# A change to a kernel

A Trainium2 kernel in raw Bass. Each change is traced through the code before it is run; then its result is given, and at the end why.

## The inputs

From the reference program:

~~~python
D_MODEL = 1024
BATCH = 1
SEQ = 256
DEPTH = 2
GRID_W = 64
CTX_LEN = 256
CHUNK = 128
A_GROUPS = 4
A_W = D_MODEL // 2
A_GROUP_DIM = A_W // A_GROUPS
B_HEAD_DIM = 64
B_W = D_MODEL // 2
B_HEADS = B_W // B_HEAD_DIM
WIN_H = 8
WIN_W = 16
MIX_IN = 2 * A_W + 3 * B_W
MIX_OUT = A_W + B_W
CONV_K = 31
CONV_W = D_MODEL
FFN = 4 * D_MODEL
N_EVEN = (DEPTH + 1) // 2
N_ODD = DEPTH // 2
EPS = 1e-6
NEG = -1e30
DEPTH_2 = 1
HEAD_DIM = 64
MOBA_HEADS = 8
DSA_HEADS = 8
N_HEADS = MOBA_HEADS + DSA_HEADS
MIX_WIDTH = N_HEADS * HEAD_DIM
MOBA_WIDTH = MOBA_HEADS * HEAD_DIM
DSA_WIDTH = DSA_HEADS * HEAD_DIM
MOBA_BLOCK = 256
MOBA_TOPK = 3
IDX_HEADS = 4
IDX_DIM = 64
DSA_TOPK_MAX = 256
N_BUCKETS = 32
MAX_DISTANCE = 4096
PEER_HEADS = 8
PEER_NKEYS = 128
PEER_EXPERTS = PEER_NKEYS * PEER_NKEYS
PEER_DKEY = 256
PEER_TOPK = 16
Q_CHUNK = 128
T_CHUNK = 128
PROJ_WIDTH = 3 * MOBA_WIDTH + 3 * DSA_WIDTH + IDX_HEADS * IDX_DIM + IDX_DIM + IDX_HEADS
_drawn_inputs = setup_inputs
def setup_inputs(seed=0):
    out = dict(first_inputs(seed))
    for name, value in second_inputs(seed + 1).items():
        if name != "x":
            out[name + "_2"] = value
    return out
def setup_inputs(seed=0):
    import zlib
    import numpy as np
    out = dict(_drawn_inputs(seed))
    spreads = {}
    factors = {'ln_v_g': 5.24,
     'b_sp': 2.967,
     'rpb': 8.0,
     'b_pw1': 8.0,
     'b_dw': 6.36,
     'ln_c_g': 4.646,
     'ln_c_b': 8.0,
     'b_pw2': 7.309,
     'b_ada_2': 3.113,
     'norm_attn_2': 6.692,
     'norm_ffn_2': 6.301,
     'norm_final_2': 2.798}
    for name, (base, spread) in spreads.items():
        noise = np.random.default_rng([zlib.crc32(name.encode()), seed]).standard_normal(out[name].shape)
        drawn = base * np.exp(spread * noise) if base else spread * noise
        out[name] = __import__('jax').numpy.asarray(drawn.astype(out[name].dtype))
    for name, factor in factors.items():
        out[name] = (out[name] * factor).astype(out[name].dtype)
    return out
~~~

## The kernel

This version passes the check below. Parts that the changes do not touch are left out, as marked.

~~~python
from contextlib import ExitStack
import concourse.bass as bass
from concourse import mybir
F32 = mybir.dt.float32
F32R = mybir.dt.float32r
U32 = mybir.dt.uint32
ALU = mybir.AluOpType
ACT = mybir.ActivationFunctionType
AX = mybir.AxisListType
NEG = -1e30
GONE = -3e38
EPS = 1e-6
COLS = [("c", 8), ("cc", 8), ("bm0", 48), ("bm1", 48), ("bm2", 48), ("ng", 32), ("lng", 4),
        ("bpw1", 16), ("wdw", 248), ("bdw", 8), ("lcg", 8), ("lcb", 8), ("bpw2", 8), ("na", 8), ("nf", 8), ("fg", 8)]
class Steps:
    def __init__(self, sem, names):
        self.sem, self.n = sem, 0
        self.at = {name: i + 1 for i, name in enumerate(names)}
        assert len(self.at) == len(names)
    def __getitem__(self, name):
        return self.sem, self.at[name]
    def then_inc(self, ins, name):
        self.n += 1
        assert self.at[name] == self.n, (name, self.at[name], self.n)
        ins.then_inc(self.sem, 1)
# ... lines 26 to 28 left out
    def wait_ge(self, sem, value):
        if self.met.get(sem.name, 0) < value:
            self.eng.wait_ge(sem, value)
            self.met[sem.name] = value
    def then_inc(self, ins):
        ins.then_inc(self.own, 1)
        self.n += 1
    def wait_own(self):
        self.wait_ge(self.own, self.n)
def weight_units():
# ... lines 39 to 41 left out
    out += [("w_out", half, "down", i) for half in range(2) for i in range(4)]
    blocks = []
    for l in range(2):
        for s in range(9):
            blocks += [(f"ff1_{l}", s, "rows")] if s < 8 else []
            blocks += [(f"ff2_{l}", s - 1, "down")] if s else []
# ... lines 48 to 54 left out
def program(nc, A, out):
    es = ExitStack()
    with es:
        def sb(name, shape, dt=F32):
            return es.enter_context(nc.sbuf_tensor(name, shape, dt))
        def sem(name):
            return es.enter_context(nc.semaphore(name))
        te, ve, se, ge, sp = nc.tensor, nc.vector, nc.scalar, nc.gpsimd, nc.sync
        pe, dv, ac = Front(te), Front(ve, sem("own_dve")), Front(se, sem("own_act"))
# ... lines 64 to 77 left out
        onesn = sb("onesn", [128, 128])
# ... lines 79 to 96 left out
        ps = [es.enter_context(nc.psum_tensor(f"ps{i}", [128, 512], F32)) for i in range(8)]
# ... lines 98 to 162 left out
        for name, b, kind, u in units:
# ... lines 164 to 168 left out
            elif name == "w_out":
# ... lines 170 to 180 left out
            used.append(new[-1])
        row_at = {name: i for i, name in enumerate(row_tiles)}
        def row_bank(name):
            return ps[row_at[name] % 2]
        def emptied_by(name):
            w, b, u = name[:3] if len(name) > 2 else (name[0], 0, 0)
            if w == "iw" or w in ("w_out", "w_out2"):
                return "V"
            if w == "wq":
                return "A"
            if (w, b) == ("w_in", 0):
                return "AV"[u % 2]
            if (w, b) in (("w_in", 1), ("w_in2", 6)) or w in ("ff1_0", "ff1_1", "pw2"):
                return "VA"[w != "w_in2" or u != 1]
            if w == "pw1":
                return "AV"[u % 2]
            if len(name) == 4 and (w, b) in (("w_in", 3),):
                return "AV"[name[3]]
            if len(name) == 4 and (w, b) in (("w_in", 4), ("w_in2", 2), ("w_in2", 5)):
                return "AV"[name[3] % 2]
# ... lines 201 to 206 stand in the diff
            if name[0] == "gmix":
                return g_out[name[1]]
            return out_a[name] if emptied_by(name) == "A" else out_v[name]
        s_hi = sem("act_hi")
        s_lo = sem("dve_lo")
        s_slot = [sem(f"slot{i}") for i in range(6)]
        def wm0_at(kt):
            return ((0, 1, 2, 3, 4, 5, 0, 1)[kt], 1 + kt // 6)
        W0 = first["wq", 0]
        L0 = W0 // 2
        def pair_slot(L):
            return (L + 2) % 4 if L < L0 + 6 else (L + 4) % 4
        def pair_in(L):
            turn = L // 4 + 1 if L < L0 + 6 else (L - 2) // 4 + 2
            return s_slot[pair_slot(L)], 16 * ((2 if pair_slot(L) < 2 else 1) + turn)
        def mod_in(q):
            return s_slot[4 + q % 2], 16 * (q // 2 + 2)
        def unit_src(i):
            return ring[:, pair_slot(i // 2), i % 2 * 1024:i % 2 * 1024 + 1024]
        def unit_dst(i, half):
            return WB[:, i % 3, half, :]
        s_const, s_cols, s_x, s_row_c, s_c = sem("const"), sem("cols_in"), sem("x_in"), sem("crow_in"), sem("ctx_in")
        s_wsp, s_bsp, s_b1, s_b2, s_sub, s_nf = (sem(n) for n in ("wsp_in", "bsp_in", "bias1_in", "bias2_in", "sub_in", "nf_in"))
        s_sc, s_mp, s_row_a, s_row_v = sem("act_silu"), sem("pe_mod_slice"), sem("act_mod_rows"), sem("dve_mod_rows")
        s_mod, s_crow = sem("dve_mod_step"), sem("act_silu_row")
        s_g2d, s_g2p, s_g2 = sem("dve_g2_diag"), sem("pe_g2_row"), sem("dve_g2_row")
        norms = ["x0", "ctx", "mlp0", "conv", "ln", "mlp1", "b2", "fin", "ik", "ffn"]
# ... lines 234 to 241 stand in the diff
        hs = ["x0", "ctx", "mlp0", "conv", "mlp1", "b2", "ffn"]
        n_sc = Steps(sem("dve_scaled"), [(n, k) for n in hs for k in range(8)])
        n_hi = Steps(sem("act_h_hi"), [(n, k) for n in hs for k in range(8)])
        h_in = Steps(sem("dve_h_lo"), [(n, k) for n in hs for k in range(8)])
        m0 = Steps(sem("pe_mod0"), ["c"])
        m0_out = Steps(sem("dve_mod0"), ["c", "cc", "ca"])
        x_done = Steps(sem("dve_x"), [("mlp0", k) for k in range(8)] + [("pw2", k) for k in range(8)]
                       + [("mlp1", k) for k in range(8)] + [("fin", k) for k in range(8)])
        g_norm = sem("dve_gate")
        g_mix = Steps(sem("pe_gate_mix"), [0, 1])
        g_out = Steps(sem("dve_gate_mix"), [0, 1])
        heads = [(a, i) for a in "ABC" for i in range(16)]
        order = {"A": [(n, 2 * p + j) for p in range(4) for n in range(2) for j in range(2)],
                 "B": [(n, h) for n in range(2) for h in range(8)]}
        order["C"] = order["B"]
        last_head = {a: [max(i for i in range(16) if order[a][i][0] == n) for n in range(2)] for a in "ABC"}
        outs = [(a, n) for a in "ABC" for n in range(2)]
        a_qk, a_tr = Steps(sem("pe_qk"), heads), Steps(sem("pe_turn"), heads)
        a_pv, a_ot = Steps(sem("pe_pv"), heads), Steps(sem("pe_out_turn"), outs)
        a_s, a_max = Steps(sem("dve_score"), heads), Steps(sem("dve_max"), heads)
        a_ctx, a_p = Steps(sem("act_ctx_score"), heads[:16]), Steps(sem("act_exp"), heads)
        a_pta = Steps(sem("act_turned"), [x for x in heads if x[1] % 2 == 0])
        a_ptv = Steps(sem("dve_turned"), [x for x in heads if x[1] % 2])
        a_on = Steps(sem("dve_o"), outs)
        cats = [("a", 0), ("a", 1)] + outs
        cat_h, cat_l = Steps(sem("act_cat"), cats), Steps(sem("dve_cat"), cats)
        relu_a = Steps(sem("act_relu_square"), [(l, s, m) for l in range(2) for s in range(8) for m in range(4)])
        relu_h = Steps(sem("act_relu_hi"), [(l, s, m) for l in range(2) for s in range(8) for m in range(4)])
        relu_l = Steps(sem("dve_relu_lo"), [(l, s, m) for l in range(2) for s in range(8) for m in range(4)])
        CV, CP = (0, 1, 2, 3, 4), (5, 6, 7)
        s_pad, s_diag, s_tap, s_mean, s_cen = sem("dve_pad"), sem("act_diag"), sem("pe_tap"), sem("pe_mean"), sem("dve_centred")
        y_v, y_a = Steps(sem("dve_conv"), CV), Steps(sem("act_conv"), CP)
# ... lines 274 to 286 left out
        share = {"w_in": 1.6, "w_out": 0.9, "ff1_0": 0.7, "ff2_0": 0.7, "pw2": 1, "ff1_1": 0.6, "ff2_1": 0.6,
# ... lines 288 to 296 left out
        xsrc = {"x0": xT, "ctx": cT, "mlp0": xT, "conv": xT, "ln": yc, "mlp1": xT, "fin": xT, "b2": xT, "ffn": xT}
        moment_bank = {n: ps[2][:, 0:256] for n in norms}
        squares_of = {n: cT if n in ("b2", "fin") else sq for n in norms}
        hbuf = {n: (XH, XL) if n == "ctx" else (hH, hL) for n in hs}
        def x_ready(n, k):
            if n == "x0":
                return s_x, 16
            if n == "ctx":
                return s_c, 16
            if n == "mlp0":
                return out_v["w_out", 1, k // 2, 0]
            if n == "conv":
                return x_done["mlp0", k]
            if n == "ln":
                return s_cen, k + 1
            if n == "mlp1":
                return x_done["pw2", k]
            if n in ("fin", "b2"):
                return x_done["mlp1", k]
# ... lines 316 to 322 left out
        fill = {0: [("w_in", 3, 1)], 1: [("w_in", 1, 0)], 2: [("w_in", 1, 1)], 3: [("w_in", 1, 2)], 4: [("w_in", 1, 3)],
                5: [("w_in", 3, 2)], 6: [("w_in", 0, 0)], 7: [("w_in", 0, 1)], 8: [("w_in", 3, 3)], 9: [("w_in", 0, 2)],
                10: [("w_in", 0, 3)], 13: [("w_out", 0, 0)], 14: [("w_out", 0, 1)], 16: [("w_out", 0, 2)], 17: [("w_out", 0, 3)]}
# ... lines 326 to 338 left out
        def dve():
# ... lines 340 to 378 left out
            def affine(i, layer, half, g):
                V.then_inc(ve.scalar_tensor_tensor(out=ab[:, i, :], in0=M[:, layer, 24 * half + 8:24 * half + 16],
# ... lines 381 to 393 left out
            def copy_out(name, dst, src):
                V.wait_ge(*dense[name])
                out_v.then_inc(ve.tensor_copy(dst, src), name)
            def residual(name, kt, gate):
                V.wait_ge(*dense[name])
# ... lines 399 to 405 left out
            r = rstd("x0")
# ... lines 407 to 417 left out
            norm("x0", ab[:, 0, :], M[:, 0, 0:8], r)
# ... lines 419 to 427 left out
            norm("ctx", ab[:, 5, :], M[:, 3, 0:8], rstd("ctx"))
# ... lines 429 to 486 left out
                        V.wait_ge(*a_s[a, i])
                        a_max.then_inc(ve.tensor_reduce(sums[:, 16 + i:17 + i], Pb, AX.X, ALU.max, negate=True), (a, i))
                    if 1 <= i <= 16 and (i - 1) % 2:
                        nk = keys(a, order[a][i - 1][0])
                        V.wait_ge(*a_tr[a, i - 1])
                        if i >= 3:
                            V.wait_ge(*a_pv[a, i - 3])
                        a_ptv.then_inc(ve.tensor_copy(PT2[:, 1, 0:nk], T_BANK[:, 0:nk]), (a, i - 1))
                    if due:
                        out(due.pop())
                    if i - 2 in last_head[a]:
                        due.append(last_head[a].index(i - 2))
                    if i == 17:
                        out(due.pop())
                    aside(i)
                    yield
            def biased_a(i, n, h, nk, p, Pb):
                V.wait_ge(s_b1, 16)
                a_s.then_inc(ve.scalar_tensor_tensor(out=Pb[:, 0:256], in0=p[:, 0:256], scalar=0.125, in1=bv1[:, h, n, :],
                                                     op0=ALU.mult, op1=ALU.add), ("A", i))
# ... lines 507 to 517 stand in the diff
            def aside_a(i):
                if i == 11:
                    for n in range(2):
                        p = row_bank(("gmix", n))
                        V.wait_ge(*g_mix[n])
                        V.wait_ge(s_bsp, 16)
                        V.wait_ge(s_gelu_u, 1)
                        for g in range(4):
                            c = slice(g * 128, g * 128 + 128)
                            V.then_inc(ve.scalar_tensor_tensor(out=gsq[:, c], in0=p[:, c], scalar=col["lng"][:, g:g + 1],
                                                               in1=bsp[:, c], op0=ALU.mult, op1=ALU.add))
                        V.wait_own()
                        g_out.then_inc(ve.tensor_tensor(mixed[n].rearrange("p (g c) -> p g c", g=4),
                                                        gsq.rearrange("p (g c) -> p g c", g=4),
                                                        uT[:, :, n * 128:n * 128 + 128], ALU.mult), n)
                        V.wait_ge(*g_out[n])
                if i == 12:
                    for n in range(2):
                        cat_lo(0, n, mixed[n], ("a", n))
                for w, b, u in fill.get(i, ()):
                    unit(unit_at[w, b, u])
# ... lines 539 to 544 left out
                    if w == "w_out":
# ... lines 546 to 551 left out
            for u in range(4):
                into_x(1, u)
                unit(unit_at["w_out", 1, u])
            def mlp(l, i_ab, g):
                n = f"mlp{l}"
                have_mod(l, 4)
                affine(i_ab, l, 1, g)
                norm(n, ab[:, i_ab, :], M[:, l, 24:32], rstd(n))
                tails = []
                def tail():
                    if tails:
                        s, m = tails.pop(0)
                        V.wait_ge(*relu_h[l, s, m])
                        relu_l.then_inc(ve.tensor_tensor(rL[s % 2][:, m, :], relu[:, s % 2, m, :], f(rH[s % 2][:, m, :]),
                                                         ALU.subtract), (l, s, m))
                for s in range(9):
                    if s < 8:
                        for u in range(4):
                            unit(first[f"ff1_{l}", s] + u)
                            tail()
                            tails.append((s, u))
                    if s:
                        for u in range(4):
                            if s < 8:
                                unit(first[f"ff2_{l}", s - 1] + u)
                            if u == 0:
# ... lines 578 to 586 stand in the diff
                                unit(first[f"ff2_{l}", s - 1] + u)
            mlp(0, 1, col["ng"][:, 8:16])
            have_mod(1, 2)
            affine(2, 1, 0, col["ng"][:, 16:24])
            norm("conv", ab[:, 2, :], M[:, 1, 0:8], rstd("conv"))
            ve.memset(yp[:, :, 0:15], 0.0).then_inc(s_pad, 1)
            ve.memset(yp[:, :, 271:286], 0.0).then_inc(s_pad, 1)
            V.wait_ge(s_pad, 2)
            ve.tensor_tensor(ab[:, 4, :], M[:, 1, 16:24], col["bpw2"], ALU.mult).then_inc(s_pw2, 1)
            def glu(kt):
                return ("pw1", (2 * kt + 1) // 4, (2 * kt + 1) % 4, 0)
            def taps(kt):
                V.wait_ge(*out_v[glu(kt)])
                V.then_inc(ve.tensor_scalar(yc[:, kt, :], yp[:, kt, 0:256], wdw[:, 0, kt:kt + 1], col["bdw"][:, kt:kt + 1],
                                            ALU.mult, ALU.add))
                t = V.n
                yield True
                for k in range(1, 31):
                    V.wait_ge(V.own, t)
                    ins = ve.scalar_tensor_tensor(out=yc[:, kt, :], in0=yp[:, kt, k:k + 256], scalar=wdw[:, k, kt:kt + 1],
                                                  in1=yc[:, kt, :], op0=ALU.mult, op1=ALU.add)
# ... lines 608 to 625 left out
            for s in range(4):
                for u in range(4):
                    kt = (4 * s + u) // 2
                    if u % 2:
                        name = glu(kt)
                        V.wait_ge(*dense[name])
# ... lines 632 to 663 left out
            norm("b2", ab[:, 3, :], M[:, 2, 0:8], rstd("b2"))
# ... lines 665 to 669 left out
            r1 = rstd("fin")
# ... lines 671 to 674 left out
            for j in range(2):
                V.wait_ge(*dense["iw", j])
                out_v.then_inc(ve.tensor_scalar(iw[:, j, :], ps[4 + j][:, 0:4], 0.5, None, ALU.mult), ("iw", j))
            for kt in range(8):
                x_done.then_inc(ve.scalar_tensor_tensor(out=xT[:, kt, :], in0=xT[:, kt, :], scalar=col["fg"][:, kt:kt + 1],
                                                        in1=r1, op0=ALU.mult, op1=ALU.mult), ("fin", kt))
# ... lines 681 to 754 left out
            norm("ffn", ab[:, 5, :], M[:, 2, 24:32], rstd("ffn"))
# ... lines 756 to 858 left out
            for l in range(128):
# ... lines 860 to 869 left out
                if l == 44:
                    V.wait_ge(s_g2p, 1)
                    for half in range(2):
                        ve.tensor_copy(g2row[:, half * 512:half * 512 + 512], ps[2 + half][:, :]).then_inc(s_g2, 1)
# ... lines 874 to 879 left out
        def act():
            S = ac
            hi_at = [0]
            def ahead(i):
                while hi_at[0] < min(i + 3, NU):
# ... lines 885 to 887 left out
                    if j >= 3:
                        S.wait_ge(*dense[used[j - 3]])
                    se.activation(unit_dst(j, 0), unit_src(j), ACT.Copy).then_inc(s_hi, 1)
            def square(n, kt):
                S.wait_ge(*x_ready(n, kt))
                g = {"scale": fgs[:, kt:kt + 1]} if n == "b2" else {}
                squared.then_inc(se.activation(squares_of[n][:, kt, :], xsrc[n][:, kt, :], ACT.Square, **g), (n, kt))
            def root(n):
                k = 1 if n == "ik" else 2 if n == "b2" else 0
                S.wait_ge(*moment[n])
                S.wait_ge(s_eps, 4)
                r_root.then_inc(se.activation(rr[:, norms.index(n) % 2, :], moment_bank[n], ACT.Sqrt, bias=eps[:, k:k + 1]), n)
# ... lines 900 to 905 left out
            def copy_out(name, dst, src, fn=ACT.Copy):
                S.wait_ge(*dense[name])
# ... lines 908 to 912 left out
            for kt in range(8):
                square("x0", kt)
            root("x0")
# ... lines 916 to 921 left out
            norm("x0", M[:, 0, 0:8])
            for u in range(4):
# ... lines 924 to 931 left out
                for kt in (2 * u, 2 * u + 1):
                    square("ctx", kt)
            root("ctx")
            norm("ctx", M[:, 3, 0:8])
# ... lines 936 to 942 left out
            def cat_hi(base, n, src, name):
                S.wait_ge(*(g_out[n] if name[0] == "a" else a_ot[name]))
                S.wait_ge(*dense["w_in", 3, 3, 1])
# ... lines 946 to 1007 left out
            for u in range(4):
                ahead(unit_at["w_out", 1, u])
                if u == 2:
                    sqrt_next()
                for kt in (2 * u, 2 * u + 1):
                    square("mlp0", kt)
            root("mlp0")
            def mlp(l):
# ... lines 1016 to 1018 left out
                def tail():
                    if tails:
                        s, m = tails.pop(0)
                        S.wait_ge(*relu_a[l, s, m])
                        if s >= 2:
                            S.wait_ge(*dense[f"ff2_{l}", s - 2, 3])
                        relu_h.then_inc(se.activation(rH[s % 2][:, m, :], relu[:, s % 2, m, :], ACT.Copy), (l, s, m))
                for s in range(9):
# ... lines 1027 to 1038 left out
                    if s:
                        for u in range(4):
                            ahead(first[f"ff2_{l}", s - 1] + u)
                            if u == 0:
                                tail()
                            if s == 8:
                                if u == 2:
                                    sqrt_next()
                                for kt in (2 * u, 2 * u + 1):
                                    square("conv" if l == 0 else "b2", kt)
            mlp(0)
            root("conv")
            norm("conv", M[:, 1, 0:8])
            for s in range(4):
                for u in range(4):
                    ahead(first["pw1", s] + u)
                    kt = (4 * s + u) // 2
                    if u % 2 == 0:
                        name = ("pw1", s, u, 0)
                        S.wait_ge(*dense[name])
# ... lines 1059 to 1081 left out
            for b in range(2):
                for u in range(4):
                    ahead(first["pw2", b] + u)
                    kt, name = 4 * b + u, ("pw2", b, u, 0)
                    S.wait_ge(*dense[name])
# ... lines 1087 to 1090 left out
                    square("mlp1", kt)
            root("mlp1")
            mlp(1)
            root("b2")
            norm("b2", M[:, 2, 0:8])
            for kt in range(8):
                square("fin", kt)
            i0 = first["w_in2", 6]
            for u in range(3):
# ... lines 1100 to 1103 left out
                if u == 2:
                    S.wait_ge(*dense[name])
                    S.wait_ge(*h_in["b2", 7])
                    se.activation(sq[:, 0, :], row_bank(name)[:, 0:256], ACT.Square).then_inc(s_isq, 1)
                    copy_out(name, ik, row_bank(name)[:, 0:256])
            root("fin")
# ... lines 1110 to 1133 left out
            for b in range(2):
                for u in range(4):
# ... lines 1136 to 1138 left out
                    square("ffn", 4 * b + u)
            ahead(W0)
            root("ffn")
            norm("ffn", M[:, 2, 24:32])
# ... lines 1143 to 1185 left out
            for l in range(128):
# ... lines 1187 to 1192 left out
                if l == 26:
                    S.wait_ge(*dense[used[-1]])
                    for t in range(4):
                        S.wait_ge(s_xnp, t + 1)
                        se.activation(xN[:, t // 2, t % 2 * 512:t % 2 * 512 + 512], ps[6 + t % 2][:, :], ACT.Copy).then_inc(s_xn, 1)
                if l == 65:
                    S.wait_ge(s_ms, 1)
                    se.activation(sums[:, 62:63], sums[:, 62:63], ACT.Sqrt).then_inc(s_msr, 1)
                if l % 8 == 3 and l // 8 + 2 < 16:
                    chosen(l // 8 + 2)
            S.wait_ge(s_ms, 2)
            se.activation(sums[:, 63:64], sums[:, 63:64], ACT.Sqrt).then_inc(s_msr, 1)
        def pool():
            G = po
            def add_square(n, kt):
                s8 = squares_of[n]
                G.wait_ge(*squared[n, kt])
                if kt > 1:
                    G.wait_ge(*presum[n, kt - 1])
                presum.then_inc(ge.tensor_tensor(s8[:, 0, :], s8[:, 0, :], s8[:, kt, :], ALU.add), (n, kt))
            ge.memset(ident[:], 0.0).then_inc(s_const, 1)
            ge.memset(ones[:], 1.0).then_inc(s_const, 1)
            ge.memset(onesn[:], 1.0 / 1024).then_inc(s_const, 1)
            G.wait_ge(s_const, 1)
# ... lines 1217 to 1232 stand in the diff
                nk = 128 * (n + 1)
                G.wait_ge(s_sco, 3 * n + 3)
                ge.affine_select(out=sco[:, 0:nk], in_=sco[:, 0:nk], compare_op=ALU.is_ge, fill=NEG, base=n * 128,
                                 pattern=[[-1, nk]], channel_multiplier=1).then_inc(s_caus, 1)
            G.wait_ge(s_pen, 2)
            G.wait_ge(s_mod, NM)
            G.wait_ge(s_b2, 16)
            ge.tensor_tensor(bp0, bv2[:, 8:16, 128:256], pen[:, 0, 0:128].unsqueeze(1).broadcast_to([128, 8, 128]),
                             ALU.add).then_inc(s_bp, 1)
            G.wait_ge(s_bp, 1)
# ... lines 1243 to 1249 stand in the diff
            ge.tensor_copy(identr[:], ident[:]).then_inc(s_idr, 1)
            def gather(l):
                n, h, k0 = LOTS[l]
                G.wait_ge(s_eu, 8 * n + h + 1)
                for i in range(2):
                    g = 2 * l + i
                    if row_prev[g] is not None:
                        G.wait_ge(s_mix, row_prev[g] + 1)
                    sm, _ = row_in(g)
                    nc.gpsimd.indirect_dma_start(row_ap[row_of[g]], None, A["uv"],
                                                 bass.IndirectOffsetOnAxis(ap=eu[:, h, k0 + i:k0 + i + 1], axis=0)).then_inc(sm, 16)
            G.wait_ge(s_mod, NM)
            gather(0)
            gather(1)
            gather(2)
            for k in (4, 5, 6, 7):
                G.wait_ge(s_hi, W0 + k + 1)
                G.wait_ge(s_lo, W0 + k + 1)
            for l in range(3, 128):
                if l == G1 // 2:
                    G.wait_ge(*dense[used[-1]])
                gather(l)
        def pe_():
            T = pe
            at = [0]
            def mean_square(n, kt):
                T.wait_ge(*squared[n, kt])
                mm = te.matmul(moment_bank[n], onesn[:], sq[:, kt, :], start=(kt == 0), stop=(kt == 7))
                if kt == 7:
# ... lines 1279 to 1289 stand in the diff
                wh, wl = WB[:, i % 3, 0, :], WB[:, i % 3, 1, :]
                T.wait_ge(s_lo, i + 1)
                T.wait_ge(s_hi, i + 1)
                if row_at[name] >= 2:
                    T.wait_ge(*empty(row_tiles[row_at[name] - 2]))
                o = row_bank(name)[:, 0:256]
                for kt in range(8):
                    T.wait_ge(*ready(kt))
                    c = slice(kt * 128, kt * 128 + 128)
                    te.matmul(o, wh[:, c], hi[:, kt, :], start=(kt == 0), stop=False)
                    te.matmul(o, wh[:, c], lo[:, kt, :], start=False, stop=False)
                    mm = te.matmul(o, wl[:, c], hi[:, kt, :], start=False, stop=(kt == 7))
                dense.then_inc(mm, name)
            def rows2(i, names, ready, hl):
                hi, lo = hl
                for d, name in enumerate(names):
                    T.wait_ge(s_lo, i + d + 1)
                    T.wait_ge(s_hi, i + d + 1)
                    if row_at[name] >= 2:
                        T.wait_ge(*empty(row_tiles[row_at[name] - 2]))
                for kt in range(8):
                    T.wait_ge(*ready(kt))
                    c = slice(kt * 128, kt * 128 + 128)
                    for d, name in enumerate(names):
                        wh, wl = WB[:, (i + d) % 3, 0, :], WB[:, (i + d) % 3, 1, :]
                        o = row_bank(name)[:, 0:256]
                        te.matmul(o, wh[:, c], hi[:, kt, :], start=(kt == 0), stop=False)
                        te.matmul(o, wh[:, c], lo[:, kt, :], start=False, stop=False)
                        mm = te.matmul(o, wl[:, c], hi[:, kt, :], start=False, stop=(kt == 7))
                        if kt == 7:
                            dense.then_inc(mm, name)
# ... lines 1321 to 1323 left out
            def toks_unit(w, b, u, outs):
# ... lines 1325 to 1328 left out
                    for jj, ((hi, lo), ready, j, p) in enumerate(outs):
                        for k in range(2):
# ... lines 1331 to 1333 left out
                            te.matmul(p[:, :], hi[:, kt, r], wh[:, c], start=(kt == 0), stop=False)
                            te.matmul(p[:, :], hi[:, kt, r], wl[:, c], start=False, stop=False)
                            mm = te.matmul(p[:, :], lo[:, kt, r], wh[:, c], start=False, stop=(kt == 7))
                        if u == 3:
                            dense.then_inc(mm, (w, b, 3, jj))
                    if u < 3:
                        dense.then_inc(mm, (w, b, u))
            def normed(n):
                return lambda kt: h_in[n, kt]
            def mod_slice(kt):
# ... lines 1344 to 1346 left out
                for q in range(4):
                    mm = te.matmul(ps[4 + q][0:2, :], sc3[:, 0:2, kt], ring[:, slot, 512 * q:512 * q + 512],
# ... lines 1349 to 1354 left out
            mean_of_sum("x0")
            for kt in range(4, 8):
                mod_slice(kt)
            T.wait_ge(*r_root["x0"])
            for q in range(4):
                T.wait_ge(*((s_row_v, q // 2 + 1) if q % 2 else (s_row_a, q // 2 + 1)))
                for j in range(4):
                    mm = te.matmul(ps[3][:, 8 * q + 2 * j:8 * q + 2 * j + 2], rows_m[:, q, 128 * j:128 * j + 128],
                                   ident[0:2, 0:2], start=True, stop=True)
            m0.then_inc(mm, "c")
            rows2(0, [("w_in", 2, 0, 0), ("w_in", 2, 1, 0)], normed("x0"), (hH, hL))
            for u in range(2, 4):
                rows(u, ("w_in", 2, u, 0), normed("x0"), (hH, hL))
            mean_of_sum("ctx")
            toks("w_in", 4, [((hH, hL), normed("x0"), j, ps[4 + j]) for j in range(2)]
                 + [((XH, XL), normed("ctx"), j, ps[6 + j]) for j in range(2)])
            def k_rows(u):
                i = unit_at["w_in", 3, u]
                rows(i, ("w_in", 3, u, 0), normed("x0"), (hH, hL))
                rows(i, ("w_in", 3, u, 1), normed("ctx"), (XH, XL))
            def out_rows(half, u):
                i, name = unit_at["w_out", half, u], ("w_out", half, u, 0)
                wh, wl = WB[:, i % 3, 0, :], WB[:, i % 3, 1, :]
                T.wait_ge(s_lo, i + 1)
                T.wait_ge(s_hi, i + 1)
                T.wait_ge(*empty(row_tiles[row_at[name] - 2]))
                for n in range(2):
                    T.wait_ge(*(cat_l["A", n] if half else cat_l["a", n]))
                for h in range(2):
                    o = row_bank(name)[:, 256 * h:256 * h + 256]
                    for k in range(4):
                        c, kt = slice(k * 256 + h * 128, k * 256 + h * 128 + 128), 4 * half + k
# ... lines 1387 to 1392 stand in the diff
                q, k, v = att[a]["q"], att[a]["k"], att[a]["v"]
                due = []
                def out(n):
                    T.wait_ge(*a_on[a, n])
                    for j in range(4):
                        mm = te.transpose(ps[4 + n][:, j * 128:j * 128 + 128], On[:, j * 128:j * 128 + 128], ident[:])
                    a_ot.then_inc(mm, (a, n))
                for i in range(18):
                    if i < 16:
                        n, h = order[a][i]
                        nk = keys(a, n)
                        if i >= 2:
                            T.wait_ge(*a_s[a, i - 2])
                        if a == "A":
                            T.wait_ge(*empty(("w_in", 2, h // 2, 0)))
                            for o in range(2):
                                T.wait_ge(*empty(("w_in", 3, h // 2, o)))
                        a_qk.then_inc(te.matmul(s_bank(a, i)[:, 0:nk], q[r0(h):r0(h) + 64, h // 2, n * 128:n * 128 + 128],
                                                k[r0(h):r0(h) + 64, h // 2, 0:nk], start=True, stop=True), (a, i))
                    if 1 <= i <= 16:
# ... lines 1413 to 1416 left out
                        for j in range(nk // 128):
                            mm = te.transpose(T_BANK[:, j * 128:j * 128 + 128], P2[:, (i - 1) % 2, j * 128:j * 128 + 128], ident[:])
# ... lines 1419 to 1421 left out
                    if i >= 2:
# ... lines 1423 to 1425 left out
                        for j in range(nj):
                            mm = te.matmul(ps[4 + n][:, h * 64:h * 64 + 64], PT2[:, i % 2, j * 128:j * 128 + 128],
# ... lines 1428 to 1435 left out
            def between_a(i):
                if i == 11:
                    T.wait_ge(s_wsp, 16)
                    T.wait_ge(g_norm, 1)
                    for n in range(2):
                        name = ("gmix", n)
                        T.wait_ge(*empty(row_tiles[row_at[name] - 2]))
                        for g in range(4):
                            c = slice(g * 128, g * 128 + 128)
                            mm = te.matmul(row_bank(name)[:, c], gel[:, 4 * n + g, :], wsp[:, c], start=True, stop=True)
                        g_mix.then_inc(mm, n)
                for w, b, u in fill.get(i, ()):
# ... lines 1448 to 1450 left out
                    if (w, b) == ("w_in", 0):
                        rows(i_, (w, b, u, 0), normed("x0"), (hH, hL))
                    if (w, b) == ("w_in", 1):
# ... lines 1454 to 1457 left out
                        toks_unit(w, b, u, [((hH, hL), normed("x0"), j, row_bank(names[j])) for j in range(2)])
                    if w == "w_out":
# ... lines 1460 to 1467 left out
            mean_of_sum("mlp0")
            def mlp(l):
                n = f"mlp{l}"
                for s in range(9):
                    if s < 8:
                        for u in range(4):
                            i = first[f"ff1_{l}", s] + u
                            if (s, u) == (0, 0):
                                rows2(i, [(f"ff1_{l}", 0, 0, 0), (f"ff1_{l}", 0, 1, 0)], normed(n), (hH, hL))
                            if (s, u) in ((0, 0), (0, 1)):
                                continue
                            rows(i, (f"ff1_{l}", s, u, 0), normed(n), (hH, hL))
                    if s:
                        d = s - 1
                        for u in range(4):
                            i = first[f"ff2_{l}", d] + u
                            wh, wl = WB[:, i % 3, 0, :], WB[:, i % 3, 1, :]
                            T.wait_ge(s_lo, i + 1)
                            T.wait_ge(s_hi, i + 1)
                            for h in range(2):
                                o = ps[4 + u][:, 256 * h:256 * h + 256]
                                for k in range(4):
                                    T.wait_ge(*relu_l[l, d, k])
                                    c = slice(k * 256 + h * 128, k * 256 + h * 128 + 128)
                                    te.matmul(o, wh[:, c], rH[d % 2][:, k, :], start=(d == 0 and h == 0 and k == 0), stop=False,
                                              skip_group_check=True)
# ... lines 1494 to 1499 stand in the diff
            rows2(first["pw1", 0], [("pw1", 0, 0, 0), ("pw1", 0, 1, 0)], normed("conv"), (hH, hL))
            for s in range(4):
                for u in range(2 if s == 0 else 0, 4):
                    rows(first["pw1", s] + u, ("pw1", s, u, 0), normed("conv"), (hH, hL))
            for c, kt in enumerate(CP):
                T.wait_ge(*out_v["pw1", kt // 2, 2 * (kt % 2) + 1, 0])
                for k in range(31):
                    d = 31 * c + k
                    T.wait_ge(s_diag, d + 1)
                    te.matmul(ps[4 + c][:, 0:256], dg[:, d % 8, :], yp[:, kt, k:k + 256],
                              start=(k == 0), stop=(k == 30)).then_inc(s_tap, 1)
            for c, kt in enumerate(CV + CP):
                T.wait_ge(*conv_done[kt][kt])
                mm = te.matmul(ps[7][:, 0:256], onesn[:], yc[:, kt, :], start=(c == 0), stop=(c == 7))
            mm.then_inc(s_mean, 1)
            for kt in range(8):
                mean_square("ln", kt)
            for b in range(2):
                for u in range(4):
                    i = first["pw2", b] + u
# ... lines 1520 to 1523 left out
            mean_of_sum("mlp1")
            mlp(1)
            mean_of_sum("b2")
            i0 = first["w_in2", 6]
            rows2(i0, [("w_in2", 6, 0, 0), ("w_in2", 6, 1, 0)], normed("b2"), (hH, hL))
            for u in range(2, 3):
                rows(i0 + u, ("w_in2", 6, u, 0), normed("b2"), (hH, hL))
            mean_of_sum("fin")
            T.wait_ge(s_isq, 1)
            T.wait_ge(*r_root["fin"])
            moment.then_inc(te.matmul(ps[2][:, 0:256], onesn[:], sq[:, 0, :], start=True, stop=True), "ik")
# ... lines 1535 to 1537 left out
            for j in range(2):
                r = slice(j * 128, j * 128 + 128)
                for kt in range(8):
                    c = slice(kt * 128, kt * 128 + 4)
                    o = ps[4 + j][:, 0:4]
                    te.matmul(o, hH[:, kt, r], WB[:, i % 3, 0, c], start=(kt == 0), stop=False)
                    te.matmul(o, hH[:, kt, r], WB[:, i % 3, 1, c], start=False, stop=False)
                    mm = te.matmul(o, hL[:, kt, r], WB[:, i % 3, 0, c], start=False, stop=(kt == 7))
                dense.then_inc(mm, ("iw", j))
            def pick_steps():
# ... lines 1548 to 1550 left out
                for n in range(2):
                    nk = 128 * (n + 1)
                    for h in range(4):
                        if 4 * n + h:
                            T.wait_ge(s_pks, 4 * n + h)
                        te.matmul(ps[2][:, 0:nk], iq[r0(h):r0(h) + 64, h // 2, n * 128:n * 128 + 128],
# ... lines 1557 to 1561 left out
            for b in (0, 1):
                for u in range(4):
                    i = first["w_in2", b] + u
                    rows(i, ("w_in2", b, u, 0), normed("b2"), (hH, hL))
                    next(pick, None)
            T.wait_ge(*out_v["iw", 1])
            toks("w_in2", 2, [((hH, hL), normed("b2"), j, ps[4 + j]) for j in range(2)])
            next(pick, None)
            next(pick, None)
            toks("w_in2", 5, [((hH, hL), normed("b2"), j, ps[6 + j]) for j in range(2)])
# ... lines 1572 to 1580 left out
            for b in (3, 4):
                for u in range(4):
                    rows(first["w_in2", b] + u, ("w_in2", b, u, 0), normed("b2"), (hH, hL))
# ... lines 1584 to 1597 left out
            mean_of_sum("ffn")
            def key_scores(h):
                for n in range(2):
# ... lines 1601 to 1604 left out
                    for k in range(2):
                        mm = te.matmul(ps[2 + n][:, k * 128:k * 128 + 128], pq[:, 2 * (h % 2) + k, n * 128:n * 128 + 128],
                                       subk[:, 2 * h + k, :], start=True, stop=True)
                    mm.then_inc(s_scp, 1)
            def mix(l):
                n, h, k0 = LOTS[l]
                for i in range(2):
                    g = 2 * l + i
                    T.wait_ge(s_dg, g + 1)
                    for q in range(2):
                        mm = te.matmul(ps[4 + 2 * n + q][:, :], diag[:, g % 8, :],
# ... lines 1616 to 1618 left out
            def query(k):
                rows(W0 + k, ("wq", k // 4, k % 4, 0), normed("ffn"), (hH, hL))
            def turn_h(t):
                if t >= 2:
                    T.wait_ge(s_hn, t - 1)
                for k in range(4):
                    o = ps[6 + t % 2][:, k * 128:k * 128 + 128]
                    c, kt = slice(t // 2 * 128, t // 2 * 128 + 128), 4 * (t % 2) + k
                    te.matmul(o, hH[:, kt, c], identr[:], start=True, stop=False)
                    mm = te.matmul(o, hL[:, kt, c], identr[:], start=False, stop=True)
                mm.then_inc(s_hnp, 1)
            T.wait_ge(s_sub, 16)
            rows2(W0, [("wq", 0, 0, 0), ("wq", 0, 1, 0)], normed("ffn"), (hH, hL))
            T.wait_ge(*r_done["ffn"])
# ... lines 1633 to 1645 left out
            for l in range(128):
# ... lines 1647 to 1651 left out
                if l == 24:
                    T.wait_ge(s_hn, 4)
                    for t in range(4):
                        if t >= 2:
                            T.wait_ge(s_xn, t - 1)
                        for k in range(4):
                            mm = te.transpose(ps[6 + t % 2][:, k * 128:k * 128 + 128],
                                              xT[:, 4 * (t % 2) + k, t // 2 * 128:t // 2 * 128 + 128], ident[:])
                        mm.then_inc(s_xnp, 1)
                if l == 42:
                    for j in range(8):
                        T.wait_ge(s_g2d, j + 1)
                        mm = te.matmul(ps[2 + j // 4][:, j % 4 * 128:j % 4 * 128 + 128], ones[:],
# ... lines 1665 to 1737 left out
def kernel(**inputs):
# ... lines 1739 to 1756 left out
    arr["cxT"] = channels(x["ctx"])
# ... lines 1758 to 1764 left out
    dense = {"w_in": x["w_in"][0], "w_out": x["w_out"][0], "pw2": x["w_pw2"][0], "w_out2": x["w_out_2"][0],
             "wq": x["peer_wq_2"][0]}
    for i in range(2):
        dense[f"ff1_{i}"], dense[f"ff2_{i}"] = x["w_ff1"][i], x["w_ff2"][i]
    w = x["w_pw1"][0].reshape(1024, 2, 8, 128)[:, ::-1]
    dense["pw1"] = w.transpose(0, 2, 1, 3).reshape(1024, 2048)
    w = x["w_in_2"][0]
    dense["w_in2"] = np.concatenate([w[:, 0:3328], w[:, 3328:3392], w[:, 3328:3392], w[:, 3392:3396],
                                     np.zeros((1024, 124), w.dtype)], axis=1)
    def unit(name, b, kind, u):
        w = dense[name]
# ... lines 1776 to 1798 left out
    b2 = np.where(d >= 0, x["rel_bias_2"][:, bucket], np.float32(NEG))
    arr["bias2"] = np.ascontiguousarray(b2.transpose(1, 0, 2).reshape(128, 4096))
# ... lines 1801 to 1806 left out
~~~

## The check

Each version is built for the chip and then run in the instruction-level simulator with its race detector on. The run must end, and the outputs must be finite and agree with the reference within bounds. A version can fail by a data race, a semaphore race, a deadlock, NaN or inf, wrong values, a read of memory that it has not written, or a refusal by the build. The simulator fills memory that was never written with NaN and refuses most reads of bytes that still belong to an earlier tile.

## Change 1, to the kernel above

~~~diff
--- before.py
+++ after.py
@@ -201,6 +201,7 @@
             return "AV"[u % 2]
         emptied = [n for n in dense_names if len(n) == 4 or n[0] == "iw"]
         dense = Steps(sem("pe_dense"), dense_names)
+        half_out = Steps(sem("pe_first_half"), [(w, u) for w in ("w_out", "ff2_0", "ff2_1") for u in range(4)])
         out_a = Steps(sem("act_empties"), [n for n in emptied if emptied_by(n) == "A"])
         out_v = Steps(sem("dve_empties"), [n for n in emptied if emptied_by(n) == "V"])
         def empty(name):
@@ -234,8 +235,8 @@
         moment = Steps(sem("pe_moment"), norms)
         squared = Steps(sem("act_square"), [(n, k) for n in norms[:6] for k in range(8)]
                         + [(n, k) for n in ("b2", "fin") for k in range(8)] + [("ffn", k) for k in range(8)])
-        presum = Steps(sem("pool_presum"), [(n, k) for n in ("x0", "ctx", "mlp0", "conv", "mlp1") for k in range(1, 7)]
-                       + [("b2", k) for k in range(1, 7)] + [("fin", k) for k in range(1, 8)] + [("ffn", k) for k in range(1, 7)])
+        presum = Steps(sem("pool_presum"), [(n, k) for n in ("x0", "ctx", "mlp0", "conv", "mlp1") for k in range(1, 6)]
+                       + [("b2", k) for k in range(1, 6)] + [("fin", k) for k in range(1, 8)] + [("ffn", k) for k in range(1, 6)])
         r_root, r_done = Steps(sem("act_root"), norms), Steps(sem("dve_rstd"), norms)
         g_var, g_root = sem("dve_gate_var"), sem("act_gate_root")
         s_eps, s_sg, s_gelu_u = sem("dve_eps"), sem("act_fg_root"), sem("act_gelu_u")
@@ -507,11 +508,14 @@
             gate = gate_steps()
             def into_x(half, u):
                 name = ("w_out", half, u, 0)
-                V.wait_ge(*dense[name])
                 if half:
                     V.wait_ge(*out_v["w_out", 0, u, 0])
                 for i in range(2):
                     kt = 2 * u + i
+                    if half and i == 0:
+                        V.wait_ge(*half_out["w_out", u])
+                    else:
+                        V.wait_ge(*dense[name])
                     ins = ve.scalar_tensor_tensor(out=xT[:, kt, :], in0=row_bank(name)[:, 256 * i:256 * i + 256],
                                                   scalar=M[:, 0, 16 + kt:17 + kt], in1=xT[:, kt, :], op0=ALU.mult, op1=ALU.add)
                 out_v.then_inc(ins, name)
@@ -578,9 +582,9 @@
                                 tail()
                             if s == 8:
                                 have_mod(l, 5)
-                                V.wait_ge(*dense[f"ff2_{l}", 7, u])
                                 for i in range(2):
                                     kt = 2 * u + i
+                                    V.wait_ge(*(dense[f"ff2_{l}", 7, u] if i else half_out[f"ff2_{l}", u]))
                                     x_done.then_inc(ve.scalar_tensor_tensor(
                                         out=xT[:, kt, :], in0=ps[4 + u][:, 256 * i:256 * i + 256],
                                         scalar=M[:, l, 40 + kt:41 + kt], in1=xT[:, kt, :], op0=ALU.mult, op1=ALU.add), (n, kt))
@@ -1217,16 +1221,11 @@
             ge.affine_select(out=ident[:], in_=ident[:], compare_op=ALU.not_equal, fill=1.0, base=0,
                              pattern=[[-1, 128]], channel_multiplier=1).then_inc(s_const, 1)
             for n in ("x0", "ctx"):
-                for kt in range(1, 7):
+                for kt in range(1, 6):
                     add_square(n, kt)
-            for kt in range(1, 7):
-                add_square("mlp0", kt)
-            for kt in range(1, 7):
-                add_square("conv", kt)
-            for kt in range(1, 7):
-                add_square("mlp1", kt)
-            for kt in range(1, 7):
-                add_square("b2", kt)
+            for n in ("mlp0", "conv", "mlp1", "b2"):
+                for kt in range(1, 6):
+                    add_square(n, kt)
             for kt in range(1, 8):
                 add_square("fin", kt)
             for n in range(2):
@@ -1243,7 +1242,7 @@
             for h in range(8, 16, 4):
                 ge.tensor_tensor(bv2[:, h:h + 4, :], bv2[:, h:h + 4, :], pen[:, 1, :].unsqueeze(1).broadcast_to([128, 4, 256]),
                                  ALU.add).then_inc(s_bp, 1)
-            for kt in range(1, 7):
+            for kt in range(1, 6):
                 add_square("ffn", kt)
             G.wait_ge(*cat_l["C", 1])
             ge.iota(io16, pattern=[[1, 16]], base=0, channel_multiplier=0, allow_small_or_imprecise_dtypes=True).then_inc(s_const, 1)
@@ -1279,11 +1278,11 @@
                     moment.then_inc(mm, n)
             def mean_of_sum(n):
                 s8 = squares_of[n]
-                T.wait_ge(*presum[n, 7 if n == "fin" else 6])
+                T.wait_ge(*presum[n, 7 if n == "fin" else 5])
                 mm = te.matmul(moment_bank[n], onesn[:], s8[:, 0, :], start=True, stop=(n == "fin"))
-                if n != "fin":
-                    T.wait_ge(*squared[n, 7])
-                    mm = te.matmul(moment_bank[n], onesn[:], s8[:, 7, :], start=False, stop=True)
+                for kt in () if n == "fin" else (6, 7):
+                    T.wait_ge(*squared[n, kt])
+                    mm = te.matmul(moment_bank[n], onesn[:], s8[:, kt, :], start=False, stop=(kt == 7))
                 moment.then_inc(mm, n)
             def rows(i, name, ready, hl, half=0):
                 hi, lo = hl
@@ -1387,6 +1386,8 @@
                         te.matmul(o, wh[:, c], XH[:, kt, :], start=(h == 0 and k == 0), stop=False, skip_group_check=True)
                         te.matmul(o, wh[:, c], XL[:, kt, :], start=False, stop=False, skip_group_check=True)
                         mm = te.matmul(o, wl[:, c], XH[:, kt, :], start=False, stop=(k == 3), skip_group_check=True)
+                    if half and h == 0:
+                        half_out.then_inc(mm, ("w_out", u))
                 dense.then_inc(mm, name)
             k_rows(0)
             def head_steps(a, aside):
@@ -1494,6 +1495,8 @@
                                     te.matmul(o, wh[:, c], rL[d % 2][:, k, :], start=False, stop=False, skip_group_check=True)
                                     mm = te.matmul(o, wl[:, c], rH[d % 2][:, k, :], start=False, stop=(d == 7 and k == 3),
                                                    skip_group_check=True)
+                                if d == 7 and h == 0:
+                                    half_out.then_inc(mm, (f"ff2_{l}", u))
                             dense.then_inc(mm, (f"ff2_{l}", d, u))
             mlp(0)
             mean_of_sum("conv")
~~~

### Trace

1. The hunks, in order.
 - Hunk 1: new semaphore `pe_first_half`, wrapped as `half_out`, 12 steps named (w, u).
 - Hunk 2: `presum` shortened to k = 1..5 for all norms but "fin" (1..7).
 - Hunk 3: `into_x`; for half 1, i = 0 the DVE waits `half_out["w_out", u]` in place of `dense`. Touches `row_bank(name)[:, 0:256]` and xT.
 - Hunk 4: `mlp` residual; for i = 0 the wait becomes `half_out[f"ff2_{l}", u]`. Touches `ps[4 + u]`.
 - Hunks 5 and 6: Pool loops run 1..5, for x0, ctx, mlp0, conv, mlp1, b2 and later ffn.
 - Hunk 7: `mean_of_sum` on PE sums slices 0, 6, 7 into `ps[2][:, 0:256]`.
 - Hunks 8 and 9: PE increments `half_out` on the last matmul of h = 0 in `out_rows` and in the last ff2 pass.

2. Step order of `half_out`. The list is ("w_out", 0..3), ("ff2_0", 0..3), ("ff2_1", 0..3), values 1..12. The producer has `if half and h == 0`, so only half 1 with u = 0..3 counts; then `if d == 7 and h == 0` in mlp(0), then mlp(1). Provided the half-1 `out_rows` calls run in u order (their call site is left out), the assertion in `Steps.then_inc` is met at 1, 2, ..., 12. All increments come from one engine, and matmuls complete in program order according to the Trainium skill's TensorE page, so each threshold has one meaning. No two increments land on one instruction: `half_out` sits on the last matmul of h = 0, `dense` on the last of h = 1.

3. Pool against the shortened `presum`. Does every name get made in order? The list is x0, ctx, mlp0, conv, mlp1 (5 each, values 1..25), b2 (26..30), fin (31..37), ffn (38..42). Pool runs x0, ctx; then mlp0, conv, mlp1, b2; then fin; later ffn with 1..5. First trip: `add_square("x0", 1)` gives 1; ("x0", 5) gives 5; ("b2", 5) gives 30; ("fin", 7) gives 37; ("ffn", 5) gives 42. The counts agree.

4. Value of the mean. Slice 0 holds squares 0..5 after `presum[n, 5]`. PE issues `start=True` on slice 0, then kt = 6 with `stop=False` and kt = 7 with `stop=True`. That is eight squares, each once. For fin the tuple is empty, the first matmul carries both start and stop, and `mm` is still bound. `moment` is incremented on the last one. The sum is right.

5. Who may overwrite slice 6 while PE now reads it? ACT, for one, writes `sq[:, 6, :]` at the next norm. After x0 comes `root("x0")`, which waits `moment["x0"]`, before `square("ctx", kt)`; `root("mlp0")` stands before the conv squares, and `root("b2")` before the fin squares into cT. The moment comes after the slice-6 matmul, so this write-after-read is closed. The read itself is preceded by `T.wait_ge(*squared[n, kt])` for kt = 6. Pool no longer touches slice 6 except in fin. Any use of `presum[n, 6]` in unprinted lines cannot be checked here.

6. `into_x` with half = 1, u = 0. PE, in `out_rows(1, 0)`: h = 0 runs 12 matmuls into `row_bank(name)[:, 0:256]`; the last increments `half_out` to 1. PE then goes straight on to h = 1: 12 matmuls into `row_bank(name)[:, 256:512]`, with no wait between. The DVE, released by `V.wait_ge(*half_out["w_out", u])`, runs `scalar_tensor_tensor` with `in0=row_bank(name)[:, 0:256]`.

7. Are the bytes in conflict? Columns 0..255 are final: the h = 1 matmuls have `start=False`, so they clear no written bits and write other columns. By address the two accesses are disjoint, and the values are those that the old wait gave.

8. Are the banks in conflict? `row_bank` returns `ps[row_at[name] % 2]`, and each `ps[i]` is [128, 512] F32, which is 512 × 4 = 2048 bytes: exactly one bank. Both halves lie in it, on all 128 partitions, hence in all four quadrants. The Trainium skill's PSUM page states that a TensorE write and a VectorE read in one bank and quadrant at one time raise PSUM_COLLISION even at disjoint columns, and that guarding must go by bank, not by address. Could anything hold PE back during h = 1? The loop over k holds only three `te.matmul` calls; the cat_l, weight and empty waits stand before the h loop. Could anything hold the DVE back? For i = 0 only `out_v["w_out", 0, u, 0]`, its own earlier step, stands before it. So nothing orders the DVE read against the twelve h = 1 matmuls. In the earlier version `dense[name]`, on the last h = 1 matmul, did that.

9. Is the overlap real or only nominal? Twelve matmuls with 256 columns each follow the increment, and the DVE waits on that very increment. If the DVE reaches its wait first, its read starts while PE is still writing; a late DVE would escape. In the order of program waits the pair is unordered on any schedule.

10. The same in `mlp`, s = 8. At u = 0, d = 7, `half_out["ff2_0", 0]` fires after h = 0 of `ps[4]`; PE proceeds to `ps[4][:, 256:512]`, where its `relu_l[l, 7, k]` waits were already met during h = 0. The DVE reads `ps[4][:, 0:256]` for kt = 0. Middle trip u = 2: bank `ps[6]`, alike. Last trip u = 3 in mlp(1): `ps[7]`, alike. The i = 1 read is behind `dense`, so it is safe; only the i = 0 read is exposed, eight times over the two layers beside four in `w_out`.

11. The remaining waits. Row-bank reuse: `out_v` is incremented on the i = 1 instruction, so `empty` still covers both reads. `x_done` is incremented per kt after the read. The DVE waits move forward only, and PE never waits on a DVE step made later than `half_out`, so no cycle arises.

12. Weighing. The presum changes close by steps 3 to 5, and the numbers would be right by address. The early residual read puts the DVE and PE in one PSUM bank at once with nothing to order them, first in `w_out` half 1. The forecast is that the race detector reports a PSUM bank conflict there. Some doubt remains as to whether its check goes by bank or by bytes.

Verdict before the run: it fails with a data race (chance of passing: 17 in 100).

### Result

The version failed with a data race.

~~~text
PsumBankConflict: PSUM bank conflict (core 0): DVE READ(ps0) and the earlier PE WRITE(ps0) both use PSUM bank 0, partitions 0-31, and nothing orders them: the earlier instruction is PE instruction #862 and engine DVE is only synchronized with PE instructions through #850.
Prior Instruction I-8726 :  PE Matmult out=[dt.float32@ps0_set+256:[[512, 128], [1, 256]]] in=[dt.float32r@XB_set+1792:[[4096, 128], [1, 256]], dt.float32r@WB_set+1920:[[6144, 128], [1, 128]]] start_tensor_calc=False stop_tensor_calc=True tile_size=(128, 128) tile_position=(0, 0)  update:S[pe_dense]++1
Current Instruction I-422 : DVE TensorScalarPtr wait:S[pe_first_half]>=1 out=[dt.float32@xT_set:[[2048, 128], [1, 256]]] in=[dt.float32@ps0_set:[[512, 128], [1, 256]], dt.float32@M_set+16:[[192, 128], [1, 1]], dt.float32@xT_set:[[2048, 128], [1, 256]]] op0=AluOpType.mult reverse0=False op1=AluOpType.add reverse1=False apply_transpose=False is_tensor_scalar_addr=False is_scalar_tensor_tensor=True is_tensor_tensor_scan=False negate_second_output=False 
~~~

## Trying a fix

Step 8 found it: in ps0, DVE I-422 waits `pe_first_half` >= 1 and reads columns 0..255 while PE I-8726 writes from column 256. Step 10 names the twin in `mlp`. A unit's halves need separate banks, with PE waiting before reusing either.

~~~diff
--- before.py
+++ after.py
@@ -183,4 +183,6 @@
         def row_bank(name):
             return ps[row_at[name] % 2]
+        def down_bank(u, h):
+            return ps[4 + 2 * (u % 2) + h][:, 256 * (u // 2):256 * (u // 2) + 256]
         def emptied_by(name):
             w, b, u = name[:3] if len(name) > 2 else (name[0], 0, 0)
@@ -517,5 +519,6 @@
                     else:
                         V.wait_ge(*dense[name])
-                    ins = ve.scalar_tensor_tensor(out=xT[:, kt, :], in0=row_bank(name)[:, 256 * i:256 * i + 256],
+                    src = down_bank(u, i) if half else row_bank(name)[:, 256 * i:256 * i + 256]
+                    ins = ve.scalar_tensor_tensor(out=xT[:, kt, :], in0=src,
                                                   scalar=M[:, 0, 16 + kt:17 + kt], in1=xT[:, kt, :], op0=ALU.mult, op1=ALU.add)
                 out_v.then_inc(ins, name)
@@ -587,5 +590,5 @@
                                     V.wait_ge(*(dense[f"ff2_{l}", 7, u] if i else half_out[f"ff2_{l}", u]))
                                     x_done.then_inc(ve.scalar_tensor_tensor(
-                                        out=xT[:, kt, :], in0=ps[4 + u][:, 256 * i:256 * i + 256],
+                                        out=xT[:, kt, :], in0=down_bank(u, i),
                                         scalar=M[:, l, 40 + kt:41 + kt], in1=xT[:, kt, :], op0=ALU.mult, op1=ALU.add), (n, kt))
                                 unit(first[f"ff2_{l}", s - 1] + u)
@@ -1381,8 +1384,9 @@
                     T.wait_ge(*(cat_l["A", n] if half else cat_l["a", n]))
                 for h in range(2):
-                    o = row_bank(name)[:, 256 * h:256 * h + 256]
+                    o = down_bank(u, h) if half else row_bank(name)[:, 256 * h:256 * h + 256]
+                    opens = u < 2 if half else h == 0
                     for k in range(4):
                         c, kt = slice(k * 256 + h * 128, k * 256 + h * 128 + 128), 4 * half + k
-                        te.matmul(o, wh[:, c], XH[:, kt, :], start=(h == 0 and k == 0), stop=False, skip_group_check=True)
+                        te.matmul(o, wh[:, c], XH[:, kt, :], start=(opens and k == 0), stop=False, skip_group_check=True)
                         te.matmul(o, wh[:, c], XL[:, kt, :], start=False, stop=False, skip_group_check=True)
                         mm = te.matmul(o, wl[:, c], XH[:, kt, :], start=False, stop=(k == 3), skip_group_check=True)
@@ -1487,9 +1491,11 @@
                             T.wait_ge(s_hi, i + 1)
                             for h in range(2):
-                                o = ps[4 + u][:, 256 * h:256 * h + 256]
+                                o = down_bank(u, h)
+                                if d == 7 and u >= 2:
+                                    T.wait_ge(*x_done[n, 2 * (u - 2) + h])
                                 for k in range(4):
                                     T.wait_ge(*relu_l[l, d, k])
                                     c = slice(k * 256 + h * 128, k * 256 + h * 128 + 128)
-                                    te.matmul(o, wh[:, c], rH[d % 2][:, k, :], start=(d == 0 and h == 0 and k == 0), stop=False,
+                                    te.matmul(o, wh[:, c], rH[d % 2][:, k, :], start=(d == 0 and u < 2 and k == 0), stop=False,
                                               skip_group_check=True)
                                     te.matmul(o, wh[:, c], rL[d % 2][:, k, :], start=False, stop=False, skip_group_check=True)
~~~

Units 0 and 1 use banks 4, 5 and 6, 7 at columns 0..255; units 2 and 3 reuse them at 256..511. The `x_done` wait guards reuse in `mlp`; `w_out` has the two-back `empty` wait, likely unit u - 2. Starts for u < 2 clear each bank's bits once. The DVE produces the awaited steps from earlier units, so no cycle is expected. The main risk is a left-out user of ps[6] or ps[7] near `w_out` half 1. Chance of passing: 85 in 100.

The patched version passed the check.

The pass bears out that a unit's two halves in separate banks satisfy the checker; the patched version was not run on a chip. This cures the fault: the early read and the shortened `presum` both stay. In the last `ff2` pass PE's units 2 and 3 now wait on `x_done` as well. The `w_out` and `mlp` hunks were not tested apart, and the forecast's unit u - 2 and free ps[6] and ps[7] rested on left-out lines.

## Why change 1 failed

The deciding rule is that a TensorE write and a VectorE read are to be ordered by bank and quadrant, not by address; it comes from the message and from the Trainium skill's PSUM page alike. Before the change, `dense`, made on the last h = 1 matmul, held both reads back. A chip would be harmed when the two overlap: the same page gives status 1004 and mostly wrong read data. Not run on a chip.

The trace in hindsight. The forecast was right, and step 8 decided it. The recount agrees: 12 steps in `half_out`, 42 in `presum`, eight exposed reads in `mlp` beside four in `w_out`. One clause of step 11 is too wide: PE does wait on DVE steps made after the `half_out` wait, such as `h_in["mlp0", k]`; its conclusion holds, since PE makes `half_out` before the `dense` step that the DVE waited for until then. The result settles the doubt in step 12: the checker goes by bank, since the columns it names are disjoint. Steps 2 and 5 rested on left-out lines, the half-1 call site and any further use of `presum[n, 6]`; the patched version keeps the presum change, so the latter doubt closes for the simulator. The order of half-1 calls is borne out for every u: the assertion in `Steps.then_inc` runs while the program is built, and the failing version was built and reached the simulator.

To carry over. When a wait is moved from the last matmul of a PSUM tile to an earlier one, check whether later matmuls still write the same 2 KiB bank and quadrants; disjoint columns do not make the early read safe.
